# A change to a kernel

A Trainium2 kernel in Tile. Each change is traced through the code before it is run; then its result is given, and at the end why.

## The inputs

From the reference program:

~~~python
D_MODEL = 1024
BATCH = 1
SEQ = 1024
DEPTH = 1
PLE_DIM = 256
N_HEADS = 8
N_KV = 2
HPG = N_HEADS // N_KV
HEAD_DIM = 64
ROT_DIM = HEAD_DIM // 4
ROPE_THETA = 500000.0
CMP_BLOCK = 32
CMP_STRIDE = 16
CMP_HIDDEN = 128
SEL_BLOCK = 64
SEL_TOPK = 16
WINDOW = 512
Q_BLOCK = 128
CONV_CH = 512
CONV_WIDTH = 31
FFN_DIM = 2816
FFN_CONV_WIDTH = 3
EPS = 1e-6
NEG = -1e30
FORCED_SCORE = 1e6
ATT_W = N_HEADS * HEAD_DIM
KV_W = N_KV * HEAD_DIM
IN_COLS = ATT_W + 6 * KV_W + 3 * N_HEADS + 2 * CONV_CH + 2 * D_MODEL
kernel_name = "hybrid_nsa_conformer_convffn_block"
_first_inputs = setup_inputs
_narrow_inputs = setup_inputs
~~~

The reference program's inputs, by name, type and shape:

~~~text
x: float32 [1, 1024, 1024]
p: float32 [1, 1, 1024, 256]
positions: int32 [1, 1024]
norm_mix_g: float32 [1, 1024]
w_in: float32 [1, 1024, 4376]
pe_k: float32 [1, 32, 64]
pe_v: float32 [1, 32, 64]
cmp_k_w1: float32 [1, 2048, 128]
cmp_k_w2: float32 [1, 128, 64]
cmp_v_w1: float32 [1, 2048, 128]
cmp_v_w2: float32 [1, 128, 64]
conv_dw_w: float32 [1, 31, 1, 512]
conv_dw_b: float32 [1, 512]
conv_ln_g: float32 [1, 512]
conv_ln_b: float32 [1, 512]
w_a: float32 [1, 512, 1024]
w_b: float32 [1, 512, 1024]
w_o: float32 [1, 1024, 1024]
norm_ffn_g: float32 [1, 1024]
w_up: float32 [1, 1024, 5632]
ffn_dw_w: float32 [1, 3, 1, 5632]
ffn_dw_b: float32 [1, 5632]
w_down: float32 [1, 2816, 1024]
norm_ple_g: float32 [1, 1024]
w_ple_gate: float32 [1, 1024, 1024]
w_ple_proj: float32 [1, 256, 1024]
norm_final_g: float32 [1024]
~~~

## The kernel

This version passes the check below. Parts that the changes do not touch are left out, as marked.

~~~python
from contextlib import ExitStack
import numpy as np
import concourse.bass as bass
import concourse.tile as tile
from concourse import mybir
from concourse._compat import with_exitstack
F32 = mybir.dt.float32
F32R = mybir.dt.float32r
BF16 = mybir.dt.bfloat16
I32 = mybir.dt.int32
AF = mybir.ActivationFunctionType
OP = mybir.AluOpType
AX = mybir.AxisListType
P = 128
T = 1024
D = 1024
KD = D // P
NCH = T // P
FFN = 2816
NF = FFN // P
CONV_CH = 512
CONV_W = 31
NEG = -1e30
EPS = 1e-6
N_CMP = 63
FG = 2
C_Q, C_KC, C_VC, C_SEL, C_WIN, C_GLU, C_GA, C_GB = 0, 512, 640, 768, 1024, 1304, 2328, 3352
O_GMIX, O_GFFN, O_GPLE, O_GFIN = 0, 8, 16, 24
O_CW = 32
O_CB = O_CW + 4 * CONV_W
O_LG = O_CB + 4
# ... lines 32 to 36 left out
N_PAR = O_PEV + 16
# ... lines 38 to 41 left out
PI_1 = 6.28125
PI_2 = 2029.0 / 2.0 ** 20
PI_3 = TWO_PI - PI_1 - PI_2
@with_exitstack
def block_kernel(ctx, tc, xT, pT, pos, par_d, w_in, ck1, ck2, cv1, cv2, w_a, w_b, w_o, w_up, w_down,
                 w_pg, w_pp, outT):
# ... lines 48 to 54 stand in the diff
        return sb.tile(shape, dt, name=f"{tag}_{count[0]}", tag=tag, bufs=BUFS.get(tag, 1))
    PB = {}
    psum = [None, None]
    def psum_banks(**banks):
        if psum[0] is not None:
            psum[0].__exit__(None, None, None)
        psum[0] = tc.tile_pool(name="ps", bufs=1, space=bass.MemoryType.PSUM, reuse_waits="tile")
        psum[1] = psum[0].__enter__()
        PB.clear()
        PB.update(banks)
    def ps(tag, shape):
        count[0] += 1
        return psum[1].tile(shape, F32, name=f"ps{tag}_{count[0]}", tag="ps" + tag, bufs=PB[tag])
    psum_banks(A=2, PT=2, O=1, F=1)
    def f(ap):
        return ap.bitcast(F32)
    def split_w(raw, shape, hi_tag="wh", lo_tag="wl"):
        hi = t(hi_tag, shape, F32R)
        lo = t(lo_tag, shape, F32R)
        nc.scalar.activation(hi, raw, AF.Copy)
        nc.gpsimd.tensor_tensor(lo, raw, f(hi), op=OP.subtract)
        return hi, lo
    def load_w(src, shape, hi_tag="wh", lo_tag="wl", raw_tag="raw"):
        raw = t(raw_tag, shape)
        nc.sync.dma_start(raw, src)
        return split_w(raw, shape, hi_tag, lo_tag)
    def mm3(out, lh, ll, rh, rl, start, stop):
        nc.tensor.matmul(out, lh, rh, start=start, stop=False)
        nc.tensor.matmul(out, lh, rl, start=False, stop=False)
        nc.tensor.matmul(out, ll, rh, start=False, stop=stop)
    def wcols(w, c0, n, k0=0, k1=KD):
        return w[k0 * P:k1 * P, c0:c0 + n].rearrange("(k p) c -> p k c", p=P)
    par = sb.tile([P, N_PAR], F32, name="par")
    nc.sync.dma_start(par, par_d)
    ident = sb.tile([P, P], F32, name="ident")
    nc.gpsimd.memset(ident, 0.0)
    nc.gpsimd.affine_select(out=ident, in_=ident, pattern=[[-1, P]], compare_op=OP.not_equal, fill=1.0,
                            base=0, channel_multiplier=1)
    ones = sb.tile([P, 1], F32, name="ones")
    nc.vector.memset(ones, 1.0)
    Rs = sb.tile([P, T], F32, name="Rs")
    rT = sb.tile([P, NCH], F32, name="rT")
# ... lines 97 to 106 stand in the diff
            pr = ps("PT", [P, 512])
            for c in range(4):
# ... lines 109 to 150 stand in the diff
    nc.gpsimd.affine_select(out=valid, in_=valid, pattern=[[0, 1]], compare_op=OP.is_ge, fill=0.0,
                            base=-31, channel_multiplier=1)
    NP = NCH + 1
    posi = sb.tile([P, NP], I32, name="posi")
    nc.vector.memset(posi, 0)
    nc.sync.dma_start(posi[:, 0:NCH], bass.AP(tensor=pos.tensor, offset=pos.offset, ap=[[1, P], [P, NCH]]))
    nc.sync.dma_start(posi[0:N_CMP, NCH:NP],
# ... lines 158 to 164 stand in the diff
    cosT = sb.tile([P, NP, 8], F32, name="cosT")
    sinT = sb.tile([P, NP, 8], F32, name="sinT")
    ang = tg[:, 16:16 + NP * 8].rearrange("p (c i) -> p c i", i=8)
    kk = tg[:, 128:128 + NP * 8].rearrange("p (c i) -> p c i", i=8)
    nc.vector.tensor_tensor(ang, posf[:, :, None].to_broadcast([P, NP, 8]),
                            inv[:, None, :].to_broadcast([P, NP, 8]), op=OP.mult)
    nc.vector.tensor_scalar(kk, ang, 1.0 / TWO_PI, MAGIC, op0=OP.mult, op1=OP.add)
    nc.vector.tensor_scalar(kk, kk, -MAGIC, None, op0=OP.add)
    for cst in (PI_1, PI_2, PI_3):
        nc.vector.scalar_tensor_tensor(ang, kk, -cst, ang, op0=OP.mult, op1=OP.add)
    PIF = 3.1415925
    nc.vector.tensor_scalar(ang, ang, PIF, -PIF, op0=OP.min, op1=OP.max)
    nc.scalar.activation(sinT, ang, AF.Sin)
    nc.vector.tensor_scalar(ang, ang, TWO_PI / 4, None, op0=OP.add)
    nc.vector.tensor_scalar(kk, ang, PIF, -TWO_PI, op0=OP.is_gt, op1=OP.mult)
    nc.vector.tensor_tensor(ang, ang, kk, op=OP.add)
    nc.vector.tensor_scalar(ang, ang, PIF, -PIF, op0=OP.min, op1=OP.max)
# ... lines 182 to 188 stand in the diff
            if len(shape) == 4:
                return a.rearrange("p (a b c) -> p a b c", b=shape[2], c=shape[3])
            if len(shape) == 3:
                return a.rearrange("p (a b) -> p a b", b=shape[2])
            return a
        tm = [vw(a) for a in tm]
        lo = (slice(None),) * (len(shape) - 1) + (slice(0, 8),)
        hi = (slice(None),) * (len(shape) - 1) + (slice(8, 16),)
        x1, x2 = v[lo], v[hi]
        e = nc.vector
        e.tensor_tensor(tm[0], x1, cos, op=OP.mult)
        e.tensor_tensor(tm[1], x2, sin, op=OP.mult)
        e.tensor_tensor(tm[2], x2, cos, op=OP.mult)
        e.tensor_tensor(tm[3], x1, sin, op=OP.mult)
        e.tensor_tensor(x1, tm[0], tm[1], op=OP.subtract)
        e.tensor_tensor(x2, tm[2], tm[3], op=OP.add)
    def z_tile(wh, wl, o=0):
        pz = ps("A", [P, T])
        for k in range(KD):
            for hf in range(2):
                s = slice(hf * 512, (hf + 1) * 512)
                mm3(pz[:, s], wh[:, k, o:o + P], wl[:, k, o:o + P], uh[k][:, s], ul[k][:, s],
                    k == 0, k == KD - 1)
        return pz
    pending = []
# ... lines 214 to 222 stand in the diff
        a = acc[j]
        w = cw[:, j, tap:tap + 1]
        if s == 0:
            nc.vector.tensor_scalar(a, y, w, par[:, O_CB + j:O_CB + j + 1], op0=OP.mult, op1=OP.add)
        else:
            nc.vector.scalar_tensor_tensor(a[:, s:], y[:, :T - s], w, a[:, s:], op0=OP.mult, op1=OP.add)
    def start_conv(j, y):
        acc[j] = t("H", [P, T])
        conv_tap(j, y, CONV_W - 1)
    for j in range(4):
        wa = w_first if j == 0 else load_w(wcols(w_in, C_GLU + j * P, P), [P, KD, P])
# ... lines 234 to 251 stand in the diff
        st = []
        def one(c):
            n = nt[c // 2][:, c % 2, :]
            pt = ps("PT", [P, CONV_CH])
            for j in range(4):
                cc = hf * 4 + c
                nc.tensor.transpose(pt[:, j * P:(j + 1) * P], acc[j][:, cc * P:(cc + 1) * P], ident)
            nc.scalar.activation(n, pt, AF.Copy)
# ... lines 260 to 263 left out
            rs = t("lrs", [P, 1])
            nc.vector.tensor_scalar(rs, mv[:, 1:2], EPS, None, op0=OP.add)
            nc.gpsimd.tensor_tensor(rs, rs, mhalf[:, 0:1], op=OP.pow)
            nc.vector.tensor_scalar(n, n, mv[:, 0:1], rs, op0=OP.subtract, op1=OP.mult)
        def back(j):
# ... lines 269 to 278 stand in the diff
        for c in range(4):
            pending.append(lambda c=c: one(c))
        for j in range(4):
            pending.append(lambda j=j: back(j))
    ln_half(0)
    ln_half(1)
    ga_d = dr.tile([D, T], F32, name="ga_d")
    gb_d = dr.tile([D, T], F32, name="gb_d")
    for j in range(KD):
        pz = z_tile(*load_w(wcols(w_in, C_GA + j * P, P), [P, KD, P]))
        g_t = t("Q", [P, T])
# ... lines 290 to 296 stand in the diff
        pz = z_tile(*load_w(wcols(w_in, col0, P), [P, KD, P]))
        zr = t("Q", [P, T])
        nc.vector.tensor_tensor(zr, pz, Rs, op=OP.mult)
        zv = zr.rearrange("p (m two) -> p two m", two=2)
        x32 = t("Q", [P, 2, 512])
        for pr in range(2):
            for g in range(2):
                nc.scalar.activation(x32[pr * 64:(pr + 1) * 64, g, :], zv[g * 64:(g + 1) * 64, pr, :], AF.Copy)
        xh, xl = split_w(x32, [P, 2, 512], "M", "M")
        w1v = w1.rearrange("(j p) h -> p j h", p=P)
        kt = t("K", [P, 1024])
        pacc = kt[:, 0:128]
        h1 = kt[:, 128:254].rearrange("p (n g) -> p n g", g=2)
        s = kt[:, 256:382].rearrange("p (n g) -> p n g", g=2)
        w2t = kt[:, 384:448]
        kv = kt[0:64, 512:640].rearrange("p (g d) -> p g d", d=64)
        kd = kt[0:64, 640:896].rearrange("p (g a d) -> p g a d", a=2, d=64)
        phid = ps("O", [P, N_CMP, 2])
# ... lines 315 to 320 stand in the diff
                if jj == 0:
# ... lines 322 to 328 stand in the diff
                    return x[:, :, jj:jj + 8 * (N_CMP - 1) + 1:8].rearrange("p g n -> p n g")
                mm3(phid, hi[:, j, :], lo[:, j, :], mv(xh), mv(xl), jj == 0, jj == 15)
        pbias = ps("F", [P, 1])
        nc.tensor.matmul(pbias, pacc, ones, start=True, stop=True)
        bias = t("cbias", [P, 1])
        nc.vector.tensor_copy(bias, pbias)
        nc.scalar.activation(h1, phid, AF.Identity, bias=bias)
        nc.vector.tensor_tensor(s, h1, h1, op=OP.mult)
        nc.vector.tensor_scalar(s, s, 0.044715, 1.0, op0=OP.mult, op1=OP.add)
        nc.vector.tensor_tensor(s, s, h1, op=OP.mult)
        nc.scalar.activation(s, s, AF.Tanh, scale=float(np.sqrt(2.0 / np.pi)))
        nc.vector.scalar_tensor_tensor(h1, s, 1.0, h1, op0=OP.add, op1=OP.mult)
        nc.sync.dma_start(w2t, w2)
        po = ps("F", [64, 2, 64])
# ... lines 343 to 345 left out
        nc.scalar.activation(kv[0:N_CMP], po[0:N_CMP], AF.Copy, scale=0.5)
        if is_k:
            rope(kv[:, :, 0:16], cosT[0:64, NCH:NP, :].to_broadcast([64, 2, 8]),
                 sinT[0:64, NCH:NP, :].to_broadcast([64, 2, 8]), [64, 2, 8])
            pk = ps("F", [P, 2, 64])
            nc.vector.tensor_copy(kd, kv[:, :, None, :].to_broadcast([64, 2, 2, 64]))
            for g in range(2):
                nc.tensor.transpose(pk[:, g, :], kd[:, g].rearrange("p a d -> p (a d)"), ident[0:64, 0:64])
            nc.scalar.activation(kcmp, pk, AF.Copy)
            nc.vector.tensor_tensor(kcmp[64:P], pk[64:P], f(kcmp[64:P]), op=OP.subtract)
        else:
# ... lines 357 to 365 stand in the diff
        for c in range(NCH):
            pz = ps("F" if c % 2 else "O", [P, n])
            for k in range(KD):
                wh, wl = hs[k // 4]
# ... lines 370 to 376 stand in the diff
        for g in range(2):
            kst[br, g] = t("K", [P, T], F32R)
        def evac(c, pz):
            z = zt[c // 4]
            nc.scalar.activation(z[:, c % 4, :], pz[:, 0:256], AF.Copy, scale=rT[:, c:c + 1])
            if n > 256:
                nc.scalar.activation(gates[:, c, :], pz[:, 256:n], AF.Tanh, scale=rTh[:, c:c + 1])
# ... lines 384 to 386 left out
            kview = z[:, :, 0:P].rearrange("p c (g d) -> p c g d", d=64)[:, :, :, 0:16]
            cs = slice(h4 * 4, h4 * 4 + 4)
            rope(kview, cosT[:, cs, None, :].to_broadcast([P, 4, 2, 8]),
                 sinT[:, cs, None, :].to_broadcast([P, 4, 2, 8]), [P, 4, 2, 8])
            vst[br, h4] = v = t("V", [P, 4, 2, P], F32R)
# ... lines 392 to 404 stand in the diff
        token_cols(c0, n, tags, evac)
    kv_branch("win", C_WIN, 280, ("wh", "wl"))
    kv_branch("sel", C_SEL, 256, ("Q", "PT"))
    nc.vector.tensor_scalar(gates, gates, 0.5, 0.5, op0=OP.mult, op1=OP.add)
    q_d = dr.tile([2, T, 256], F32, name="q_d")
    for g in range(2):
        def evac_q(c, pz, g=g):
            z = t("M", [P, 4, 64])
            nc.scalar.activation(z, pz, AF.Copy, scale=rTs[:, c:c + 1])
            rope(z[:, :, 0:16], cosT[:, c, None, :].to_broadcast([P, 4, 8]),
                 sinT[:, c, None, :].to_broadcast([P, 4, 8]), [P, 4, 8])
# ... lines 416 to 549 stand in the diff
    for j in range(4):
        cr = t("M", [P, T])
        nc.sync.dma_start(cr, c_d[j * P:(j + 1) * P, :])
        hi, lo = t("U", [P, T], F32R), t("U", [P, T], F32R)
        nc.scalar.activation(hi, cr, AF.Copy, scale=0.5)
        nc.vector.scalar_tensor_tensor(lo, cr, 0.5, f(hi), op0=OP.mult, op1=OP.subtract)
        ch.append(hi)
        cl.append(lo)
    def half_k(wd, j, xh, xl, w):
        pz = ps("A", [P, T])
        o = (j % 2) * P
        for k in range(4):
            for hf in range(2):
                s = slice(hf * 512, (hf + 1) * 512)
                mm3(pz[:, s], w[0][:, k, o:o + P], w[1][:, k, o:o + P], xh[k][:, s], xl[k][:, s], k == 0, k == 3)
        return pz
    for j in range(KD):
        if j % 2 == 0:
            w = load_w(wcols(w_b, j * P, 256, 0, 4), [P, 4, 256])
        pz = half_k(w_b, j, ch, cl, w)
        g_t = t("M", [P, T])
        nc.sync.dma_start(g_t, gb_d[j * P:(j + 1) * P, :])
        b = t("U", [P, T])
        nc.vector.scalar_tensor_tensor(b, g_t, 1.0, pz, op0=OP.add, op1=OP.mult)
        tb.append(b)
    oh, ol = [], []
    for k in range(4):
        hi, lo = t("K", [P, T], F32R), t("V", [P, T], F32R)
        nc.scalar.activation(hi, oT[k], AF.Copy)
# ... lines 579 to 585 stand in the diff
            w = load_w(wcols(w_a, j * P, 256, 0, 4), [P, 4, 256])
        pz = half_k(w_a, j, oh, ol, w)
        g_t = t("M", [P, T])
        nc.sync.dma_start(g_t, ga_d[j * P:(j + 1) * P, :])
        nc.vector.scalar_tensor_tensor(g_t, g_t, 1.0, pz, op0=OP.add, op1=OP.mult)
        nc.gpsimd.tensor_tensor(g_t, g_t, tb[j], op=OP.add)
        hi, lo = t(mtags[2 * j], [P, T], F32R), t(mtags[2 * j + 1], [P, T], F32R)
        nc.scalar.activation(hi, g_t, AF.Copy, scale=0.5)
        nc.vector.scalar_tensor_tensor(lo, g_t, 0.5, f(hi), op0=OP.mult, op1=OP.subtract)
        mh.append(hi)
        ml.append(lo)
# ... lines 597 to 603 stand in the diff
        nc.sync.dma_start(ht, xT[j * P:(j + 1) * P, :])
        pz = ps("A", [P, T])
        for k in range(KD):
            for hf in range(2):
                s = slice(hf * 512, (hf + 1) * 512)
                mm3(pz[:, s], w[0][:, k, :], w[1][:, k, :], mh[k][:, s], ml[k][:, s], k == 0, k == KD - 1)
# ... lines 610 to 616 stand in the diff
    def up_tile(cc):
        w = load_w(wcols(w_up, cc * P, P), [P, KD, P])
        pz = ps("A", [P, T])
        for k in range(KD):
            for hf in range(2):
                s = slice(hf * 512, (hf + 1) * 512)
                mm3(pz[:, s], w[0][:, k, :], w[1][:, k, :], vh[k][:, s], vl[k][:, s], k == 0, k == KD - 1)
        zr = t("U", [P, T])
        nc.vector.tensor_tensor(zr, pz, Rs, op=OP.mult)
        a = t("U", [P, T])
        fw = par[:, O_FW + 3 * cc:O_FW + 3 * cc + 3]
        nc.scalar.activation(a, zr, AF.Identity, scale=fw[:, 2:3], bias=par[:, O_FB + cc:O_FB + cc + 1])
# ... lines 629 to 642 stand in the diff
    def down_group(cs, fs):
        ws = [load_w(w_down[c * P:(c + 1) * P, :], [P, D], "Q", "PT") for c in cs]
        for j in range(KD):
            for hf in range(2):
                s = slice(hf * 512, (hf + 1) * 512)
                pd = ps("O" if hf else "PT", [P, 512])
                for i in range(len(cs)):
                    js = slice(j * P, (j + 1) * P)
                    mm3(pd, ws[i][0][:, js], ws[i][1][:, js], fs[i][0][:, s], fs[i][1][:, s], i == 0,
                        i == len(cs) - 1)
                nc.vector.tensor_tensor(h[j][:, s], h[j][:, s], pd, op=OP.add)
# ... lines 654 to 660 stand in the diff
    down_group(*prev)
    ph, pl = [], []
# ... lines 663 to 680 stand in the diff
        w = load_w(wcols(w_pg, j * P, P), [P, KD, P])
        pz = ps("A", [P, T])
        for k in range(KD):
            for hf in range(2):
                s = slice(hf * 512, (hf + 1) * 512)
                mm3(pz[:, s], w[0][:, k, :], w[1][:, k, :], vh[k][:, s], vl[k][:, s], k == 0, k == KD - 1)
        g_t = t("U", [P, T])
        nc.vector.tensor_tensor(g_t, pz, Rs, op=OP.mult)
        nc.scalar.activation(g_t, g_t, AF.Tanh, scale=0.5)
        for hf in range(2):
            s = slice(hf * 512, (hf + 1) * 512)
            pp = ps("O" if hf else "PT", [P, 512])
            o = (j % 4) * P
            for k in range(2):
# ... lines 695 to 706 stand in the diff
        nc.vector.scalar_tensor_tensor(h[j], h[j], par[:, O_GFIN + j:O_GFIN + j + 1], Rs, op0=OP.mult,
                                       op1=OP.mult)
        nc.sync.dma_start(outT[j * P:(j + 1) * P, :], h[j])
def kernel(x, p, positions, norm_mix_g, w_in, pe_k, pe_v, cmp_k_w1, cmp_k_w2, cmp_v_w1, cmp_v_w2, conv_dw_w,
           conv_dw_b, conv_ln_g, conv_ln_b, w_a, w_b, w_o, norm_ffn_g, w_up, ffn_dw_w, ffn_dw_b, w_down,
# ... lines 712 to 714 left out
    def cols(v):
# ... lines 716 to 719 left out
    packed = np.concatenate([
        cols(norm_mix_g[0]), cols(norm_ffn_g[0]), cols(norm_ple_g[0]), cols(norm_final_g),
        taps(conv_dw_w[0], CONV_W), cols(conv_dw_b[0]), cols(conv_ln_g[0]), cols(conv_ln_b[0]),
        taps(ffn_dw_w[0], 3), cols(ffn_dw_b[0]), cols(pe_k[0]), cols(pe_v[0])], axis=1)
    ins = [("xT", np.asarray(x)[0].T), ("pT", np.asarray(p)[0, 0].T), ("pos", np.asarray(positions)[0]),
           ("par", packed), ("w_in", w_in[0]), ("ck1", cmp_k_w1[0]), ("ck2", cmp_k_w2[0]),
# ... lines 726 to 729 left out
    for name, a in ins:
        a = np.ascontiguousarray(a)
        arrays[f"in_{name}"] = a
        args.append(nc.dram_tensor(f"in_{name}", a.shape, mybir.dt.from_np(a.dtype), kind="ExternalInput").ap())
    args.append(nc.dram_tensor("outT", (D, T), F32, kind="ExternalOutput").ap())
# ... lines 735 to 738 left out
~~~

## The check

Each version is built for the chip and then run in the instruction-level simulator with its race detector on. The run must end, and the outputs must be finite and agree with the reference within bounds. A version can fail by a data race, a semaphore race, a deadlock, NaN or inf, wrong values, a read of memory that it has not written, or a refusal by the build. The simulator fills memory that was never written with NaN and refuses most reads of bytes that still belong to an earlier tile. Tile gives a tile its slot at its first write; tiles of one tag take their slots in the order in which the code first writes them, while other ready work may be reordered; a deadlock over slots is found when the kernel is built. The race detector takes semaphore waits and drains, with what follows from them, as order. Queue order serves between TensorE's matmuls and transposes, except in the row-tile case below; on another engine it does not order a compute instruction's write after an earlier compute instruction's read, whatever the distance. It also counts as data races, when nothing orders them, two engines on one PSUM bank and 32-partition quadrant, reads included; two matmuls from different row tiles of one tiling mode into one bank and quadrant; and two Pool instructions in which different Q7 cores both read or both write the same 16 partitions, the cores being counted from each operand's start partition. A wait on an engine's compute instruction covers its earlier compute instructions. Most reads of SBUF or PSUM bytes last written under another tensor's name are refused, padding included.

## Change 1, to the kernel above

~~~diff
--- before.py
+++ after.py
@@ -48,7 +48,7 @@
     nc = tc.nc
     sb = ctx.enter_context(tc.tile_pool(name="sb", bufs=1))
     dr = ctx.enter_context(tc.tile_pool(name="dr", bufs=1, space=bass.MemoryType.DRAM))
-    BUFS = {"U": 16, "K": 4, "V": 4, "P": 6, "Q": 2, "PT": 2, "H": 4, "M": 4, "raw": 2, "wh": 2, "wl": 2}
+    BUFS = {"sums": 3, "nm": 4, "rr": 3, "U": 16, "K": 4, "V": 4, "PS": 4, "PW": 4, "Q": 2, "PT": 2, "H": 4, "M": 4, "raw": 2, "wh": 2, "wl": 2}
     count = [0]
     def t(tag, shape, dt=F32):
         count[0] += 1
@@ -97,10 +97,11 @@
     rTs = sb.tile([P, NCH], F32, name="rTs")
     mhalf = sb.tile([P, NCH], F32, name="mhalf")
     nc.vector.memset(mhalf, -0.5)
+    HALF = [slice(0, 512), slice(512, 1024)]
     def rstd(sq):
         pt = ps("F", [P, NCH])
         for c in range(NCH):
-            nc.tensor.matmul(pt[:, c:c + 1], sq[:, c * P:(c + 1) * P], ones, start=True, stop=True)
+            nc.tensor.matmul(pt[:, c:c + 1], sq[c // 4][:, (c % 4) * P:(c % 4 + 1) * P], ones, start=True, stop=True)
         nc.vector.tensor_scalar(rT, pt, 1.0 / D, EPS, op0=OP.mult, op1=OP.add)
         nc.gpsimd.tensor_tensor(rT, rT, mhalf, op=OP.pow)
         for hf in range(2):
@@ -109,42 +110,51 @@
                 cc = hf * 4 + c
                 nc.tensor.matmul(pr[:, c * P:(c + 1) * P], rT[:, cc:cc + 1].to_broadcast([P, P]), ident,
                                  start=True, stop=True)
-            nc.scalar.activation(Rs[:, hf * 512:(hf + 1) * 512], pr, AF.Copy)
-    def stream_in(j, src, goff, uh, ul, sq, tag="U"):
+            nc.scalar.activation(Rs[:, HALF[hf]], pr, AF.Copy)
+    def split_gain(j, src, goff, uh, ul):
         g = par[:, goff + j:goff + j + 1]
         nc.scalar.activation(uh, src, AF.Copy, scale=g)
         nc.vector.scalar_tensor_tensor(ul, src, g, f(uh), op0=OP.mult, op1=OP.subtract)
-        if j == 0:
-            nc.scalar.activation(sq, src, AF.Square)
-        else:
-            s = t(tag, [P, T])
-            nc.scalar.activation(s, src, AF.Square)
-            nc.gpsimd.tensor_tensor(sq, sq, s, op=OP.add)
+    def new_sq():
+        return [t("PW", [P, 512]) for _ in range(2)]
+    def add_sq(j, src, sq, eng):
+        for hf in range(2):
+            if j == 0:
+                nc.scalar.activation(sq[hf], src[:, HALF[hf]], AF.Square)
+            else:
+                s = t("PW", [P, 512])
+                nc.scalar.activation(s, src[:, HALF[hf]], AF.Square)
+                eng.tensor_tensor(sq[hf], sq[hf], s, op=OP.add)
     uh = [t("U", [P, T], F32R) for _ in range(KD)]
     ul = [t("U", [P, T], F32R) for _ in range(KD)]
-    sq = t("PT", [P, T])
+    sq = new_sq()
+    xts = []
     w_first = load_w(wcols(w_in, C_GLU, P), [P, KD, P])
     for k in range(KD):
         xt = t("H" if k < 4 else "M", [P, T])
         nc.sync.dma_start(xt, xT[k * P:(k + 1) * P, :])
-        stream_in(k, xt, O_GMIX, uh[k], ul[k], sq, "PT")
+        split_gain(k, xt, O_GMIX, uh[k], ul[k])
+        xts.append(xt)
+    for k in range(KD):
+        add_sq(k, xts[k], sq, nc.vector)
     rstd(sq)
     nc.vector.tensor_scalar(rTs, rT, 0.125, None, op0=OP.mult)
     rTh = sb.tile([P, NCH], F32, name="rTh")
     nc.vector.tensor_scalar(rTh, rT, 0.5, None, op0=OP.mult)
-    scr = t("P", [P, T])
-    msk = sb.tile([P, 9, P], BF16, name="msk")
+    scr = t("Q", [P, T])
+    msk = sb.tile([P, 6, P], BF16, name="msk")
     nc.gpsimd.memset(scr, 0.0)
     nc.gpsimd.affine_select(out=scr[:, 0:P], in_=scr[:, 0:P], pattern=[[-1, P]], compare_op=OP.is_ge,
                             fill=NEG, base=0, channel_multiplier=1)
     nc.gpsimd.affine_select(out=scr[:, P:2 * P], in_=scr[:, P:2 * P], pattern=[[1, P]],
                             compare_op=OP.is_gt, fill=NEG, base=0, channel_multiplier=-1)
-    cms = scr[:, 512:1024].rearrange("p (c n) -> p c n", n=64)
-    nc.gpsimd.affine_select(out=cms, in_=cms, pattern=[[P, NCH], [-16, 64]], compare_op=OP.is_ge,
-                            fill=NEG, base=-31, channel_multiplier=1)
+    cms = scr[:, 512:632]
+    nc.gpsimd.affine_select(out=cms, in_=cms, pattern=[[-16, 120]], compare_op=OP.is_ge, fill=NEG,
+                            base=16 * 56 - 31, channel_multiplier=1)
     nc.vector.memset(msk, 0.0)
-    nc.vector.tensor_copy(msk[:, 7:9, :], scr[:, 0:2 * P].rearrange("p (a b) -> p a b", b=P))
-    cmask = sb.tile([P, NCH, 64], BF16, name="cmask")
+    nc.vector.tensor_copy(msk[:, 5, :], scr[:, 0:P])
+    nc.vector.tensor_copy(msk[:, 0, :], scr[:, P:2 * P])
+    cmask = sb.tile([P, 120], BF16, name="cmask")
     nc.vector.tensor_copy(cmask, cms)
     valid = sb.tile([P, 1], F32, name="valid")
     nc.gpsimd.memset(valid, 1.0)
@@ -158,7 +168,7 @@
                       bass.AP(tensor=pos.tensor, offset=pos.offset + 31, ap=[[16, N_CMP], [1, 1]]))
     posf = sb.tile([P, NP], F32, name="posf")
     nc.vector.tensor_copy(posf, posi)
-    tg = t("P", [P, 256])
+    tg = t("PW", [P, 256])
     inv = tg[:, 0:8]
     for i in range(8):
         nc.vector.memset(inv[:, i:i + 1], INV_FREQ[i])
@@ -182,7 +192,7 @@
     nc.scalar.activation(cosT, ang, AF.Sin)
     def rope(v, cos, sin, shape):
         n = int(np.prod(shape[1:]))
-        tm = t("P", [P, 4, 64])
+        tm = t("PW", [P, 4, 64])
         tm = [tm[:, i, :] for i in range(4)]
         def vw(a):
             a = a[:shape[0], :n]
@@ -214,9 +224,8 @@
     def bg(n):
         for _ in range(min(n, len(pending))):
             pending.pop(0)()
-    cw = sb.tile([P, 4, CONV_W], F32, name="cw")
-    nc.vector.tensor_scalar(cw, par[:, O_CW:O_CW + 4 * CONV_W].rearrange("p (j k) -> p j k", k=CONV_W), 0.5,
-                            None, op0=OP.mult)
+    nc.vector.tensor_scalar(par[:, O_CW:O_CB], par[:, O_CW:O_CB], 0.5, None, op0=OP.mult)
+    cw = par[:, O_CW:O_CB].rearrange("p (j k) -> p j k", k=CONV_W)
     acc = [None] * 4
     def conv_tap(j, y, tap):
         s = CONV_W - 1 - tap
@@ -234,18 +243,16 @@
         pa = z_tile(*wa)
         ya = t("Q", [P, T])
         nc.vector.tensor_tensor(ya, pa, Rs, op=OP.mult)
-        bg(4)
         wb = load_w(wcols(w_in, C_GLU + 512 + j * P, P), [P, KD, P])
         pb = z_tile(*wb)
         yb = t("Q", [P, T])
         nc.vector.tensor_tensor(yb, pb, Rs, op=OP.mult)
         nc.scalar.activation(yb, yb, AF.Tanh, scale=0.5)
-        y = t("P", [P, T])
+        y = t("PS", [P, T])
         nc.vector.scalar_tensor_tensor(y, yb, 1.0, ya, op0=OP.add, op1=OP.mult)
         pending.append(lambda j=j, y=y: start_conv(j, y))
         for tap in range(CONV_W - 2, -1, -1):
             pending.append(lambda j=j, y=y, tap=tap: conv_tap(j, y, tap))
-        bg(4)
     c_d = dr.tile([CONV_CH, T], F32, name="c_d")
     def ln_half(hf):
         nt = [t("PT", [P, 2, CONV_CH]) for _ in range(2)]
@@ -269,10 +276,10 @@
             pt = ps("PT", [P, 512])
             for c in range(4):
                 nc.tensor.transpose(pt[:, c * P:(c + 1) * P], nt[c // 2][:, c % 2, j * P:(j + 1) * P], ident)
-            v = t("P", [P, 512])
+            v = t("PW", [P, 512])
             nc.scalar.activation(v, pt, AF.Identity, scale=par[:, O_LG + j:O_LG + j + 1],
                                  bias=par[:, O_LB + j:O_LB + j + 1])
-            th = t("P", [P, 512])
+            th = t("PW", [P, 512])
             nc.scalar.activation(th, v, AF.Tanh, scale=0.5)
             nc.vector.scalar_tensor_tensor(v, th, 1.0, v, op0=OP.add, op1=OP.mult)
             nc.sync.dma_start(c_d[j * P:(j + 1) * P, hf * 512:(hf + 1) * 512], v)
@@ -290,7 +297,6 @@
         nc.vector.tensor_tensor(g_t, pz, Rs, op=OP.mult)
         nc.scalar.activation(g_t, g_t, AF.Tanh, scale=0.5)
         nc.sync.dma_start(ga_d[j * P:(j + 1) * P, :], g_t)
-        bg(6)
     kcmp = sb.tile([P, 2, 64], F32R, name="kcmp")
     vcmp = sb.tile([64, 2, P], F32R, name="vcmp")
     def compress(col0, w1, w2, ope, is_k):
@@ -315,6 +321,7 @@
         for h8 in range(2):
             raw = t("raw", [P, 8, P])
             nc.sync.dma_start(raw, w1v[:, h8 * 8:(h8 + 1) * 8, :])
+            hi, lo = split_w(raw, [P, 8, P], "V", "V")
             for j in range(8):
                 jj = h8 * 8 + j
                 pe = par[:, ope + jj:ope + jj + 1]
@@ -322,7 +329,6 @@
                     nc.vector.tensor_scalar(pacc, raw[:, j, :], pe, None, op0=OP.mult)
                 else:
                     nc.vector.scalar_tensor_tensor(pacc, raw[:, j, :], pe, pacc, op0=OP.mult, op1=OP.add)
-            hi, lo = split_w(raw, [P, 8, P])
             for j in range(8):
                 jj = h8 * 8 + j
                 def mv(x):
@@ -357,9 +363,7 @@
             nc.scalar.activation(vcmp[:, :, 0:64], kv, AF.Copy)
             nc.vector.tensor_tensor(vcmp[:, :, 64:P], kv, f(vcmp[:, :, 0:64]), op=OP.subtract)
     compress(C_KC, ck1, ck2, O_PEK, True)
-    bg(8)
     compress(C_VC, cv1, cv2, O_PEV, False)
-    bg(8)
     gates = sb.tile([P, NCH, 24], F32, name="gates")
     def token_cols(c0, n, tags, evac):
         hs = [load_w(wcols(w_in, c0, n, h * 4, h * 4 + 4), [P, 4, n], *tags) for h in range(2)]
@@ -370,7 +374,6 @@
                 cs = slice(c * P, (c + 1) * P)
                 mm3(pz, uh[k][:, cs], ul[k][:, cs], wh[:, k % 4, :], wl[:, k % 4, :], k == 0, k == KD - 1)
             evac(c, pz)
-            bg(1)
     kst, vst = {}, {}
     def kv_branch(br, c0, n, tags):
         zt = [t("M", [P, 4, 256]) for _ in range(2)]
@@ -392,13 +395,13 @@
             vz = z[:, :, P:256].rearrange("p c (g d) -> p c g d", d=64)
             nc.scalar.activation(v[:, :, :, 0:64], vz, AF.Copy)
             nc.gpsimd.tensor_tensor(v[:, :, :, 64:P], vz, f(v[:, :, :, 0:64]), op=OP.subtract)
-            kd = t("P", [P, 4, 2, 2, 64])
-            for a in range(2):
-                nc.scalar.activation(kd[:, :, :, a, :], z[:, :, 0:P].rearrange("p c (g d) -> p c g d", d=64), AF.Copy)
             for g in range(2):
+                kd = t("PW", [P, 4, 2, 64])
+                for a in range(2):
+                    nc.scalar.activation(kd[:, :, a, :], z[:, :, g * 64:(g + 1) * 64], AF.Copy)
                 pk = ps("PT", [P, 512])
                 for i in range(4):
-                    nc.tensor.transpose(pk[:, i * P:(i + 1) * P], kd[:, i, g].rearrange("p a d -> p (a d)"), ident)
+                    nc.tensor.transpose(pk[:, i * P:(i + 1) * P], kd[:, i].rearrange("p a d -> p (a d)"), ident)
                 dst = kst[br, g][:, h4 * 512:(h4 + 1) * 512]
                 nc.scalar.activation(dst, pk, AF.Copy)
                 nc.vector.tensor_tensor(dst[64:P], pk[64:P], f(dst[64:P]), op=OP.subtract)
@@ -416,134 +419,223 @@
             nc.sync.dma_start(q_d[g, c * P:(c + 1) * P, :], z)
         token_cols(C_Q + g * 256, 256, (("wh", "wl"), ("Q", "PT"))[g], evac_q)
     bg(len(pending))
-    psum_banks(S=3, PT=3, O=1, F=1)
+    psum_banks(S=2, PT=3, O=2, F=1)
     nc.vector.tensor_scalar(gates[:, 0, 0:8], gates[:, 0, 0:8], valid, None, op0=OP.mult)
     oT = [t("H", [P, T]) for _ in range(4)]
-    def gb_half(j, hf, w):
-        pz = ps("F", [P, 512])
-        s = slice(hf * 512, (hf + 1) * 512)
-        for k in range(KD):
-            mm3(pz, w[0][:, k, :], w[1][:, k, :], uh[k][:, s], ul[k][:, s], k == 0, k == KD - 1)
-        g_t = t("M", [P, 512])
-        nc.vector.tensor_tensor(g_t, pz, Rs[:, s], op=OP.mult)
-        nc.scalar.activation(g_t, g_t, AF.Tanh, scale=0.5)
-        nc.sync.dma_start(gb_d[j * P:(j + 1) * P, s], g_t)
-    def attend(c, g):
+    jobs = [(c, g, pair) for c in range(NCH) for g in range(2) for pair in range(2)]
+    quota = [20, 18, 15, 12, 9, 8, 8, 6]
+    delayed = {}
+    clock = [0]
+    def later(n, fn):
+        delayed.setdefault(clock[0] + n, []).append(fn)
+    def tick():
+        for fn in delayed.pop(clock[0], []):
+            fn()
+        clock[0] += 1
+    def gate_matmuls():
+        nxt = load_w(wcols(w_in, C_GB, P), [P, KD, P])
+        for j in range(KD):
+            w = nxt
+            for hf in range(2):
+                if hf == 0 and j + 1 < KD:
+                    jn = C_GB + (j + 1) * P
+                    nxt = load_w(wcols(w_in, jn, P), [P, KD, P])
+                pz = ps("F", [P, 512])
+                s = slice(hf * 512, (hf + 1) * 512)
+                for k in range(KD):
+                    for i, (wa, ua) in enumerate(((w[0], uh), (w[0], ul), (w[1], uh))):
+                        nc.tensor.matmul(pz, wa[:, k, :], ua[k][:, s], start=k == 0 and i == 0,
+                                         stop=k == KD - 1 and i == 2)
+                        if not (k == KD - 1 and i == 2):
+                            yield
+                def out(j=j, s=s, pz=pz):
+                    g_t = t("M", [P, 512])
+                    nc.vector.tensor_tensor(g_t, pz, Rs[:, s], op=OP.mult)
+                    def out2():
+                        nc.scalar.activation(g_t, g_t, AF.Tanh, scale=0.5)
+                        nc.sync.dma_start(gb_d[j * P:(j + 1) * P, s], g_t)
+                    later(1, out2)
+                later(0, out)
+                yield
+    filler = gate_matmuls()
+    def blocks_of(br, c):
+        lo = 0 if br == "sel" or c < 4 else c - 4
+        return list(range(lo, c + 1))
+    def runs_of(br, c):
+        bl = blocks_of(br, c)
+        n = len(bl)
+        if br == "win" and n == 5:
+            return [(bl[0], 2, 0, 0), (bl[2], 3, 2 * P, 3)]
+        if n <= 4:
+            return [(bl[0], n, 0, 6 - n)]
+        n0 = (n + 1) // 2
+        return [(bl[0], n0, 0, 1), (bl[n0], n - n0, n0 * P, 6 - n + n0)]
+    Qs, probs, pOs, pcs = {}, {}, {}, {}
+    mrow = msk.rearrange("p a b -> p (a b)")
+    def q_load(c, g):
         qr = t("M", [P, 4, 2, 64])
         qv = q_d[g, c * P:(c + 1) * P, :].rearrange("p (h d) -> p h d", d=64)
         for a in range(2):
             nc.sync.dma_start(qr[:, :, a, :], qv)
+        Qs[c, g] = qr
+    def q_prep(c, g):
+        qr = Qs[c, g]
         pq = ps("PT", [P, 4, P])
         for h in range(4):
             nc.tensor.transpose(pq[:, h, :], qr[:, h].rearrange("p a d -> p (a d)"), ident)
-        Q = t("Q", [P, 4, 2, P], F32R)
+        Q = Qs[c, g] = t("Q", [P, 4, 2, P], F32R)
         nc.scalar.activation(Q[:, :, 0, :], pq, AF.Copy)
         nc.vector.tensor_tensor(Q[:, :, 1, :], pq, f(Q[:, :, 0, :]), op=OP.subtract)
-        probs = {}
-        def blocks_of(br):
-            if br == "sel" or c < 4:
-                return list(range(c + 1))
-            return [c - 3, c - 2, c - 1, c, c - 4]
-        def branch(br, b, pair):
-            K = kst[br, g]
-            blocks = blocks_of(br)
-            W = len(blocks) * P
-            m0 = (8 - W // P) if (br == "sel" or c < 4) else 4
-            mrow = msk.rearrange("p a b -> p (a b)")[:, m0 * P:m0 * P + W]
-            runs = []
-            for i in blocks:
-                if runs and runs[-1][0] + runs[-1][1] == i and runs[-1][1] < 4:
-                    runs[-1][1] += 1
-                else:
-                    runs.append([i, 1])
-            sums = t("sums", [P, 2])
+    def score_steps(c, g, pair):
+        steps = []
+        for b, br in ((1, "sel"), (2, "win")):
+            runs = runs_of(br, c)
+            W = len(blocks_of(br, c)) * P
+            st = {}
+            def step(a, r, br=br, b=b, runs=runs, W=W, st=st):
+                Q, K = Qs[c, g], kst[br, g]
+                h = 2 * pair + a
+                if r == 0:
+                    if a == 0:
+                        st["sums"] = t("sums", [P, 2])
+                    st["p"] = probs[c, g, br, h] = t("PS", [P, T]) if br == "sel" else t("PW", [P, 640])
+                    st["nm"] = t("nm", [P, 2])
+                p, nm, sums = st["p"], st["nm"], st["sums"]
+                i0, n, o, m0 = runs[r]
+                pS = ps("S", [P, 512])
+                for v in range(2):
+                    nc.tensor.matmul(pS[:, :n * P], Q[:, h, v, :], K[:, i0 * P:(i0 + n) * P], start=v == 0,
+                                     stop=v == 1)
+                nc.vector.tensor_tensor_reduce(out=p[:, o:o + n * P], in0=pS[:, :n * P],
+                                               in1=mrow[:, m0 * P:(m0 + n) * P], scale=-1.0,
+                                               scalar=nm[:, 0:1] if r else 3e38, op0=OP.add, op1=OP.min,
+                                               accum_out=nm[:, r:r + 1])
+                if r + 1 < len(runs):
+                    return
+                def ex():
+                    nc.scalar.activation(p[:, :W], p[:, :W], AF.Exp, bias=nm[:, r:r + 1], scale=-1.0,
+                                         accum_out=sums[:, a:a + 1])
+                later(1, ex)
+                if a == 1:
+                    def norm():
+                        rr = t("rr", [P, 2])
+                        nc.vector.reciprocal(rr, sums)
+                        for x in range(2):
+                            y = probs[c, g, br, 2 * pair + x]
+                            i = b * 8 + g * 4 + 2 * pair + x
+                            nc.gpsimd.tensor_scalar(y[:, :W], y[:, :W], rr[:, x:x + 1], gates[:, c, i:i + 1],
+                                                    op0=OP.mult, op1=OP.mult)
+                    later(2, norm)
             for a in range(2):
-                h = 2 * pair + a
-                p = t("P", [P, T])
-                nm = t("nm", [P, 2])
-                o = 0
-                for r, (i0, n) in enumerate(runs):
-                    pS = ps("S", [P, 512])
-                    for v in range(2):
-                        nc.tensor.matmul(pS[:, :n * P], Q[:, h, v, :], K[:, i0 * P:(i0 + n) * P],
-                                         start=v == 0, stop=v == 1)
-                    nc.vector.tensor_tensor_reduce(out=p[:, o:o + n * P], in0=pS[:, :n * P],
-                                                   in1=mrow[:, o:o + n * P], scale=-1.0,
-                                                   scalar=nm[:, 0:1] if r else 3e38,
-                                                   op0=OP.add, op1=OP.min, accum_out=nm[:, r:r + 1])
-                    o += n * P
-                nc.scalar.activation(p[:, :W], p[:, :W], AF.Exp, bias=nm[:, r:r + 1], scale=-1.0,
-                                     accum_out=sums[:, a:a + 1])
-                probs[br, h] = p
-            rr = t("rr", [P, 2])
-            nc.vector.reciprocal(rr, sums)
-            for a in range(2):
-                p = probs[br, 2 * pair + a]
-                i = b * 8 + g * 4 + 2 * pair + a
-                nc.gpsimd.tensor_scalar(p[:, :W], p[:, :W], rr[:, a:a + 1], gates[:, c, i:i + 1], op0=OP.mult,
-                                        op1=OP.mult)
-        def cmp_branch():
-            pS = ps("PT", [P, 4, 64])
-            for h in range(4):
-                for v in range(2):
-                    nc.tensor.matmul(pS[:, h, :], Q[:, h, v, :], kcmp[:, g, :], start=v == 0, stop=v == 1)
-            p = t("M", [P, 4, 64])
-            nm = t("nmc", [P, 4])
-            sums = t("sumc", [P, 4])
-            nc.vector.tensor_tensor(p, pS, cmask[:, c, None, :].to_broadcast([P, 4, 64]), op=OP.add)
-            nc.vector.tensor_reduce(nm, p, AX.X, OP.max)
-            nc.gpsimd.tensor_tensor(p, p, nm[:, :, None].to_broadcast([P, 4, 64]), op=OP.subtract)
+                for r in range(len(runs)):
+                    steps.append(lambda a=a, r=r, step=step: step(a, r))
+        return steps
+    def cmp_scores(c, g):
+        Q = Qs[c, g]
+        pS = ps("S", [P, 4, 64])
+        for h in range(4):
+            for v in range(2):
+                nc.tensor.matmul(pS[:, h, :], Q[:, h, v, :], kcmp[:, g, :], start=v == 0, stop=v == 1)
+        p = pcs[c, g] = t("M", [P, 4, 64])
+        nm = t("nmc", [P, 4])
+        sums = t("sumc", [P, 4])
+        nc.vector.tensor_tensor(p, pS, cmask[:, None, 56 - 8 * c:120 - 8 * c].to_broadcast([P, 4, 64]), op=OP.add)
+        nc.vector.tensor_reduce(nm, p, AX.X, OP.max)
+        nc.gpsimd.tensor_tensor(p, p, nm[:, :, None].to_broadcast([P, 4, 64]), op=OP.subtract)
+        def b1():
             nc.scalar.activation(p, p, AF.Exp)
+        def b2():
             nc.vector.tensor_reduce(sums, p, AX.X, OP.add)
             rr = t("rrc", [P, 4])
             nc.vector.reciprocal(rr, sums)
             for h in range(4):
                 nc.gpsimd.tensor_scalar(p[:, h, :], p[:, h, :], rr[:, h:h + 1],
                                         gates[:, c, g * 4 + h:g * 4 + h + 1], op0=OP.mult, op1=OP.mult)
-            return p
-        pc = cmp_branch()
-        pO = ps("O", [P, 4, P])
+        later(1, b1)
+        later(2, b2)
+    def cmp_out(c, g):
+        pc = pcs[c, g]
         pT_ = ps("PT", [P, 4, P])
         for h in range(4):
             nc.tensor.transpose(pT_[0:64, h, :], pc[:, h, :], ident)
         pt = t("PT", [P, 2, 4, P], F32R)
         nc.scalar.activation(pt[0:64, 0], pT_[0:64], AF.Copy)
         nc.vector.tensor_tensor(pt[0:64, 1], pT_[0:64], f(pt[0:64, 0]), op=OP.subtract)
-        for a in range(2):
-            nc.tensor.matmul(pO, vcmp[:, g, :], pt[0:64, a], start=a == 0, stop=False, skip_group_check=True)
-        for pair in range(2):
-            branch("sel", 1, pair)
-            branch("win", 2, pair)
-            todo = [(br, i, kb) for br in ("sel", "win") for i, kb in enumerate(blocks_of(br))]
-            cols = slice(2 * pair, 2 * pair + 2)
-            for n in range(0, len(todo), 2):
-                two = todo[n:n + 2]
-                m = len(two)
-                pT_ = ps("PT", [P, 2, 2, P])
-                for x, (br, i, kb) in enumerate(two):
-                    for a in range(2):
-                        nc.tensor.transpose(pT_[:, x, a, :], probs[br, 2 * pair + a][:, i * P:(i + 1) * P], ident)
-                pt = t("PT", [P, 2, 2, 2, P], F32R)
-                nc.scalar.activation(pt[:, 0, :m], pT_[:, :m], AF.Copy)
+        def pv():
+            pO = pOs[c, g] = ps("O", [P, 4, P])
+            for a in range(2):
+                nc.tensor.matmul(pO, vcmp[:, g, :], pt[0:64, a], start=a == 0, stop=False, skip_group_check=True)
+        later(1, pv)
+    def out_steps(c, g, pair):
+        todo = [(br, i, kb) for br in ("sel", "win") for i, kb in enumerate(blocks_of(br, c))]
+        cols = slice(2 * pair, 2 * pair + 2)
+        def step(n):
+            two = todo[n:n + 2]
+            m = len(two)
+            last = n + 2 >= len(todo)
+            pT_ = ps("PT", [P, 2, 2, P])
+            for x, (br, i, kb) in enumerate(two):
+                for a in range(2):
+                    nc.tensor.transpose(pT_[:, x, a, :], probs[c, g, br, 2 * pair + a][:, i * P:(i + 1) * P], ident)
+            pt = t("PT", [P, 2, 2, 2, P], F32R)
+            nc.scalar.activation(pt[:, 0, :m], pT_[:, :m], AF.Copy)
+            def rest():
                 nc.vector.tensor_tensor(pt[:, 1, :m], pT_[:, :m], f(pt[:, 0, :m]), op=OP.subtract)
+            def pv():
+                pO = pOs[c, g]
                 for x, (br, i, kb) in enumerate(two):
                     for a in range(2):
                         nc.tensor.matmul(pO[:, cols], vst[br, kb // 4][:, kb % 4, g, :], pt[:, a, x], start=False,
-                                         stop=n + x == len(todo) - 1 and a == 1, skip_group_check=True)
+                                         stop=last and x == m - 1 and a == 1, skip_group_check=True)
+                if last and pair == 1:
+                    later(1, lambda: flush(c, g))
+            later(1, pv)
+            return rest
+        return [lambda n=n: step(n) for n in range(0, len(todo), 2)]
+    def flush(c, g):
+        pO = pOs[c, g]
         tm = t("M", [64, 4, P])
         nc.scalar.activation(tm, pO[64:P], AF.Copy)
-        for par_ in range(2):
-            for hh in range(2):
-                h = 2 * hh + par_
-                nc.vector.tensor_tensor(oT[2 * g + hh][par_ * 64:(par_ + 1) * 64, c * P:(c + 1) * P],
-                                        pO[0:64, h, :], tm[:, h, :], op=OP.add)
-    steps = [(c, g) for c in range(NCH) for g in range(2)]
-    for n, (c, g) in enumerate(steps):
-        attend(c, g)
-        j, hf = divmod(n, 2)
-        if hf == 0:
-            w = load_w(wcols(w_in, C_GB + j * P, P), [P, KD, P])
-        gb_half(j, hf, w)
+        def add():
+            for par_ in range(2):
+                for hh in range(2):
+                    h = 2 * hh + par_
+                    nc.vector.tensor_tensor(oT[2 * g + hh][par_ * 64:(par_ + 1) * 64, c * P:(c + 1) * P],
+                                            pO[0:64, h, :], tm[:, h, :], op=OP.add)
+        later(1, add)
+    with tc.manual_schedule(engines={nc.tensor.engine, nc.scalar.engine, nc.vector.engine, nc.gpsimd.engine}):
+        q_load(0, 0)
+        q_load(0, 1)
+        q_prep(0, 0)
+        for i in range(-1, len(jobs)):
+            outs = out_steps(*jobs[i]) if i >= 0 else []
+            sc = score_steps(*jobs[i + 1]) if i + 1 < len(jobs) else []
+            n = max(len(outs) + (i >= 0 and jobs[i][2] == 0), len(sc), 4)
+            fill = quota[jobs[max(i, 0)][0]] if i >= 0 else 0
+            if i >= 0 and i + 1 == len(jobs):
+                fill = 400
+            for s in range(n):
+                rest = None
+                k = s - (n - len(outs))
+                if i >= 0 and s == 0 and jobs[i][2] == 0:
+                    cmp_out(*jobs[i][:2])
+                if 0 <= k < len(outs):
+                    rest = outs[k]()
+                if s < len(sc):
+                    sc[s]()
+                if rest is not None:
+                    rest()
+                if i + 1 < len(jobs) and s == n // 2 and jobs[i + 1][2] == 0:
+                    cmp_scores(*jobs[i + 1][:2])
+                if i + 2 < len(jobs) and s == n - 2 and jobs[i + 2][2] == 0:
+                    q_prep(*jobs[i + 2][:2])
+                if i + 4 < len(jobs) and s == n - 1 and jobs[i + 4][2] == 0:
+                    q_load(*jobs[i + 4][:2])
+                tick()
+                for _ in range(fill * (s + 1) // n - fill * s // n):
+                    next(filler, None)
+        while delayed:
+            tick()
     psum_banks(A=2, PT=2, O=1, F=1)
     tb = []
     ch, cl = [], []
@@ -579,7 +671,7 @@
         nc.vector.tensor_tensor(lo, oT[k], f(hi), op=OP.subtract)
         oh.append(hi)
         ol.append(lo)
-    mtags = ["P"] * 6 + ["Q"] * 2 + ["PT"] * 2 + ["U"] * 6
+    mtags = ["PS"] * 4 + ["Q"] * 2 + ["PT"] * 2 + ["U"] * 8
     mh, ml = [], []
     for j in range(KD):
         if j % 2 == 0:
@@ -597,7 +689,7 @@
     h = []
     vh, vl = [], []
     u2tags = ["K"] * 4 + ["V"] * 4 + ["U"] * 8
-    sq2 = t("U", [P, T])
+    sq2 = new_sq()
     for j in range(KD):
         w = load_w(wcols(w_o, j * P, P), [P, KD, P])
         ht = t("H" if j < 4 else "M", [P, T])
@@ -610,7 +702,8 @@
         nc.vector.tensor_tensor(ht, ht, pz, op=OP.add)
         h.append(ht)
         hi, lo = t(u2tags[2 * j], [P, T], F32R), t(u2tags[2 * j + 1], [P, T], F32R)
-        stream_in(j, ht, O_GFFN, hi, lo, sq2)
+        split_gain(j, ht, O_GFFN, hi, lo)
+        add_sq(j, ht, sq2, nc.gpsimd)
         vh.append(hi)
         vl.append(lo)
     rstd(sq2)
@@ -629,14 +722,14 @@
         nc.vector.scalar_tensor_tensor(a[:, 1:], zr[:, :T - 1], fw[:, 1:2], a[:, 1:], op0=OP.mult, op1=OP.add)
         nc.vector.scalar_tensor_tensor(a[:, 2:], zr[:, :T - 2], fw[:, 0:1], a[:, 2:], op0=OP.mult, op1=OP.add)
         return a
-    def up_pair(c):
+    def up_pair(c, tag):
         a = up_tile(c)
         g_t = up_tile(NF + c)
         th = t("U", [P, T])
         nc.scalar.activation(th, g_t, AF.Tanh, scale=0.5)
         nc.vector.scalar_tensor_tensor(a, th, 1.0, a, op0=OP.add, op1=OP.mult)
         nc.gpsimd.tensor_tensor(a, a, g_t, op=OP.mult)
-        hi, lo = t("P", [P, T], F32R), t("P", [P, T], F32R)
+        hi, lo = t(tag, [P, T], F32R), t(tag, [P, T], F32R)
         nc.scalar.activation(hi, a, AF.Copy, scale=0.5)
         nc.vector.scalar_tensor_tensor(lo, a, 0.5, f(hi), op0=OP.mult, op1=OP.subtract)
         return hi, lo
@@ -654,7 +747,7 @@
     prev = None
     for g0 in range(0, NF, FG):
         cs = list(range(g0, min(g0 + FG, NF)))
-        fs = [up_pair(c) for c in cs]
+        fs = [up_pair(c, "PS" if (g0 // FG) % 2 else "U") for c in cs]
         if prev is not None:
             down_group(*prev)
         prev = (cs, fs)
@@ -663,18 +756,19 @@
     for k in range(2):
         raw = t("raw", [P, T])
         nc.sync.dma_start(raw, pT[k * P:(k + 1) * P, :])
-        hi, lo = split_w(raw, [P, T], "P", "P")
+        hi, lo = split_w(raw, [P, T], "PS", "PS")
         ph.append(hi)
         pl.append(lo)
-    sq3 = t("U", [P, T])
+    sq3 = new_sq()
     vh, vl = [], []
     for j in range(KD):
         hi, lo = t(u2tags[2 * j], [P, T], F32R), t(u2tags[2 * j + 1], [P, T], F32R)
-        stream_in(j, h[j], O_GPLE, hi, lo, sq3)
+        split_gain(j, h[j], O_GPLE, hi, lo)
+        add_sq(j, h[j], sq3, nc.gpsimd)
         vh.append(hi)
         vl.append(lo)
     rstd(sq3)
-    sq4 = t("U", [P, T])
+    sq4 = new_sq()
     for j in range(KD):
         if j % 4 == 0:
             wp = load_w(wcols(w_pp, j * P, 512, 0, 2), [P, 2, 512], "Q", "PT")
@@ -695,12 +789,7 @@
                 mm3(pp, wp[0][:, k, o:o + P], wp[1][:, k, o:o + P], ph[k][:, s], pl[k][:, s], k == 0, k == 1)
             nc.vector.scalar_tensor_tensor(g_t[:, s], g_t[:, s], 1.0, pp, op0=OP.add, op1=OP.mult)
         nc.vector.scalar_tensor_tensor(h[j], g_t, 0.5, h[j], op0=OP.mult, op1=OP.add)
-        if j == 0:
-            nc.scalar.activation(sq4, h[j], AF.Square)
-        else:
-            s_ = t("U", [P, T])
-            nc.scalar.activation(s_, h[j], AF.Square)
-            nc.gpsimd.tensor_tensor(sq4, sq4, s_, op=OP.add)
+        add_sq(j, h[j], sq4, nc.vector)
     rstd(sq4)
     psum[0].__exit__(None, None, None)
     for j in range(KD):
~~~

### Trace

1. The hunks in order.
- `BUFS`: `P` (6) becomes `PS` 4 and `PW` 4; `sums`, `nm`, `rr` get 3, 4, 3.
- `rstd`, `split_gain`, `add_sq`: the sum of squares becomes two [128,512] halves in `PW`.
- `scr` moves to `Q`; `msk` shrinks to 6 blocks; `cmask` becomes one [128,120] strip.
- `cw` becomes a view of `par`, halved in place.
- The `bg` calls are removed, so all pending work runs at `bg(len(pending))`.
- `compress` splits into `V`; `kd` is per group in `PW`.
- Attention becomes a pipeline of 32 jobs with `later`, `tick`, a filler generator, banks S2 PT3 O2 F1, and `tc.manual_schedule`.
- The tail changes `mtags`, the `up_pair` tags and the square tiles.

2. Do two lasting `sq` halves starve `PW`? They hold 2 of 4 slots, and each `s` is dead after its add. The earlier `sq` in `PT` (2 slots) lived beside rotating `s` tiles in the same way, so slots come from a free pool. `rstd` reads `sq[c // 4]` at `(c % 4) * P`: c=0 reads half 0 column 0, c=5 half 1 column 128, c=7 half 1 column 384. This closes.

3. Space. Tags: U 65536, K, V, PS, H and M 16384 each, PW 4×2560=10240, Q and PT 8192 each, making 174080. `raw`, `wh` and `wl` reach [4,280] floats, 4480 B, six slots: 26880, making 200960. `Rs` 4096, `par` about 1504, `ident` 512, five small columns 160, `msk` 1536, `cmask` 256, position tiles about 160, `cosT` and `sinT` 576, `kcmp` and `vcmp` 1536, `gates` 768, small statistics about 550: about 212.6 thousand. The Trainium skill's SBUF page gives about 208 KiB usable, 212992. It fits narrowly; a few small tiles are in omitted lines. Against the old code, PS+PW adds 2048 while `msk`, `cmask` and `cw` give back 768+784+496=2048. Only the extra small slots remain, about 224.

4. Masks. Block 5 is causal, block 0 the window edge, 1 to 4 zero. With n=1, m0=5. With n=4, blocks 2..5. With n=8, runs of 4 use 1..4 and 2..5. A window of n=5 uses 0,1 and then 3,4,5, writing columns 0..255 and 256..639 of a 640-wide tile. The strip's predicate is -16m+896-31+p; with m=n+56-8c it is 128c-16n-31+p, the old one. Slices run 56:120 at c=0 to 0:64 at c=7. These close.

5. Removed `bg` calls. Four `y` tiles fill `PS` exactly. `acc` takes `H` after the `xts` reads. The `ln_half` tiles use `PT` after the projections. In-place halving of `par[:, O_CW:O_CB]` precedes every tap. `compress` uses four `V` tiles a call, dead before `vst`. No cycle shows.

6. The tail. `mtags` is 4+2+2+8=16. At the third product U holds 8 of m and 8 of `vh/vl`, exactly 16. In the FFN, U holds 8 of v, at most 4 stored `fs` and about 3 transients. PS holds 4 for odd groups; the last group, 20//2=10, uses U, leaving PS for `ph/pl`. This closes.

7. Attention tiles. Q for (1,0) is prepared at i=2, after Q(0,0) was last read at i=0. `M` holds at most one `qr`, one `pc`, one `tm` and one `g_t` in code order. Banks: 2+3+2+1=8. The filler yields 16×24=384 times; the quotas sum to 96 per job position, and the last iteration's 400 drains the rest. Every `gb_d` half is written.

8. Are selected and window probabilities normalised before their transposes? For c=0 the last window score is at s=3; `later(2, norm)` lands in the tick of s=1 of the next iteration. The sole output step has k=0 at s=4-1=3. For c=3, g=0, pair 1, the selected norms finish in the earlier iteration and window outputs begin at s=2. For c=7 the window outputs come at the fifth step. These close.

9. Is `pc` normalised before `cmp_out`? At i=-1, `score_steps(0,0,0)` gives 2 branches × 2 heads × 1 run = 4 steps, so n=4. `cmp_scores` runs at `s == n // 2`, s=2, with clock 2. `later(1, b1)` gets key 3 and `later(2, b2)` key 4. The tick ending s=3 pops key 3, the exponential. Then i=0, s=0 starts with clock 4, and `cmp_out(*jobs[i][:2])` stands at the top of that trip, before `tick()`. It issues `nc.tensor.transpose(pT_[0:64, h, :], pc[:, h, :], ident)`. Only afterwards does `tick()` pop key 4 and trace `b2`, which multiplies `pc` by `rr` and `gates`.

10. Could Tile's ordering mend this? It preserves the code's order of a read before a later write of the same tile. The transpose therefore reads raw exponentials, and the scaling by 1/sum and gate reaches nobody: `pcs[c, g]` has no reader after `cmp_out`.

11. How wide is the fault? Odd i have n = max(len(outs), len(sc), 4). At i=1: 1, 4, 4, so n=4 again. At i=13 (c=3): 4 outputs, 4 scores, n=4. At i=15 the next scores number 8, n=8, `cmp_scores` is at s=4 and `b2` in the tick of s=6, correct. So chunks 0 to 3, both groups, rows 0 to 511, get compressed attention without softmax division or gate. The `valid` zeroing of rows below 31 is lost with it, since it lives in `gates`: those rows sum all the compressed values with weight 1. Exponentials after the max subtraction lie in 0 to 1, so nothing becomes infinite. Row 500 has about 30 visible blocks and can be several times too large.

12. A second suspicion: bank F has one slot. At i=1, s=0 the filler makes trips 21 to 25. Trip 24 registers `later(0, out)`, and trip 25 starts a matmul in the next F tile. `out`, which frees the old one, is traced only in the tick of s=1, after `sc[1]`. If `manual_schedule` holds TensorE and VectorE strictly to code order, trip 25 waits for `out`, `out` stands behind a score reduction, and that reduction waits for matmuls behind trip 25: a cycle at build. If TensorE may put the ready score matmuls ahead, there is none. How strictly the block binds is not in the printed lines.

13. Weighing. The missing normalisation is certain on every legal order and gives finite wrong rows. The slot cycle would be met earlier, but only if that block forces strict order, so it stays the main alternative. The forecast is wrong values in the first 512 rows.

Verdict before the run: it gives wrong values (chance of passing: 4 in 100).

### Result

The version deadlocked.

~~~text
DeadlockException: Deadlock detected!
Tile raw_597_3909 (needed by I-3910, InstDMACopy from kernel.py::79) is waiting for a slot of tag 'raw' of pool 'sb' (bufs=2); all of that tag's slots are held by raw_450_3347, raw_520_3616.
Tile psF_417_3221 (needed by I-3222, InstMatmult from kernel.py::447) is waiting for a slot of tag 'psF' of pool 'ps' (bufs=1); all of that tag's slots are held by psF_394_3132.
If the tiles on a line above must be live at the same time, raise bufs= for their tag or give some of them another tag.
  line 824, in kernel: with tile.TileContext(nc) as tc:
~~~

## Trying a fix

Step 12 found the cycle: `psF_417` is trip 25's tile, `psF_394` still awaits `out`; `raw_450` and `raw_520`, blocking `raw_597`, are most likely downstream. Calling `out` immediately supplies the release. Step 9's early `cmp_out` is separate; `cmp_scores` moves one step earlier.

~~~diff
--- before.py
+++ after.py
@@ -456,5 +456,5 @@
                         nc.sync.dma_start(gb_d[j * P:(j + 1) * P, s], g_t)
                     later(1, out2)
-                later(0, out)
+                out()
                 yield
     filler = gate_matmuls()
@@ -626,5 +626,5 @@
                 if rest is not None:
                     rest()
-                if i + 1 < len(jobs) and s == n // 2 and jobs[i + 1][2] == 0:
+                if i + 1 < len(jobs) and s == n // 2 - 1 and jobs[i + 1][2] == 0:
                     cmp_scores(*jobs[i + 1][:2])
                 if i + 2 < len(jobs) and s == n - 2 and jobs[i + 2][2] == 0:
~~~

The F reader now precedes the next F matmul in code. With n=4, `cmp_scores` runs at s=1 and `b2` in the tick of s=3, before `cmp_out`. Recounted by code order, O needs 2 slots, `PT` 2, `Q` 2 and `M` at most 4. No tile grows. The tight SBUF total and faults in the tail hidden by the deadlock remain the risks, but the counts there close, so a pass is likely. Chance of passing: 83 in 100.

The patched version passed the check.

The pass confirms that the patched version builds without the cycle and meets the value bounds; it was not run on a chip. `out()` cures the fault, but gives up the one-step delay of the VectorE read. The `cmp_scores` move cures step 9's order and was not tested alone. Banks PT=2 and F=2 would be another place to try, untested.

## Why change 1 failed

With one slot, the next tile's first write waits for the last read of the tile before it. Where both engines keep code order, they deadlock if that read is traced after that write and something ahead of the read on its own engine needs an instruction behind the write. Here `out`'s read stood behind the reduction of `sc[1]` on VectorE, and the matmuls of `sc[1]` stood behind trip 25 on TensorE. The definition of `tc.manual_schedule` is not printed; the deadlock message and the pass both agree with a block that keeps code order. Before the change, `gb_half` read `pz` directly after its matmuls, with no such block. The second fault has its own rule: Tile keeps a read ahead of a later write, so normalisation has to be traced first.

On a chip. The build stops while the instructions are being ordered, so no program exists and nothing reaches a chip.

The trace in hindsight. Step 13 ranked step 12's cycle second because "How strictly the block binds is not in the printed lines". It did not weigh what is printed: all four compute engines are listed in `manual_schedule`, and the body interleaves work by hand. A fault at build also precedes any wrong value, as step 13 itself says. Step 7's bank total is right, but it did not set the release of the one slot against the next tile's first write.

The second fault, steps 9 to 11, recounts correctly, but the failing version was never built, so no run showed it.

Step 7's "at most one `qr`" is false at the start, where `q_load(0, 0)` and `q_load(0, 1)` both precede `q_prep(0, 0)`; four `M` slots cover that.

To carry over. When a hand-ordered schedule defers the read of a tile whose tag has one slot, check that the read is traced before the next tile of that tag is first written. If it is not, follow what stands ahead of the read on its own engine.
